# A change to a kernel

A Trainium2 kernel in raw Bass. Each change is traced through the code before it is run; then its result is given, and at the end why.

## The inputs

From the reference program:

~~~python
D_MODEL = 1024
BATCH = 1
SEQ = 256
DEPTH = 2
DEC_BATCH = 8
DEC_SEQ = 4
PAST_LEN = 256
PAGE_SIZE = 128
HEAD_DIM = 64
H_A = 8
H_B = 8
KV_B = 2
G_B = H_B // KV_B
H_IDX = 8
D_IDX = 64
MOBA_BLOCK = 256
MOBA_TOPK = 3
DSA_TOPK = 256
NUM_BUCKETS = 32
MAX_DISTANCE = 128
D_CONV = D_MODEL
CONV_W = 3
N_GROUPS = 4
EXPERTS_PER_GROUP = 8
N_EXPERTS = N_GROUPS * EXPERTS_PER_GROUP
EXPERT_TOPK = 2
D_EXPERT = D_MODEL // 2
EXPERT_ROWS = 128
MOBA_Q_CHUNK = 32
DSA_Q_CHUNK = 128
LN_EPS = 1e-5
N_ATTN_LAYERS = (DEPTH + 1) // 2
N_CONV_LAYERS = DEPTH // 2
ATTN_COLS = (H_A * HEAD_DIM, H_A * HEAD_DIM, H_A * HEAD_DIM,
             H_B * HEAD_DIM, KV_B * HEAD_DIM, KV_B * HEAD_DIM,
             H_IDX * D_IDX, D_IDX, H_IDX)
ATTN_SPLITS = tuple(int(s) for s in np.cumsum(ATTN_COLS)[:-1])
ATTN_IN = sum(ATTN_COLS)
ATTN_OUT = (H_A + H_B) * HEAD_DIM
kernel_name = 'hybrid_moba_dsa_shortconv_hmoe_step'
F32 = jnp.float32
~~~

The reference program's inputs, by name, type and shape:

~~~text
x_prompt: float32 [1, 256, 1024]
x_sample: float32 [8, 4, 1024]
cache_k_a: float32 [1, 20, 128, 8, 64]
cache_v_a: float32 [1, 20, 128, 8, 64]
cache_k_b: float32 [1, 20, 128, 2, 64]
cache_v_b: float32 [1, 20, 128, 2, 64]
cache_k_idx: float32 [1, 20, 128, 64]
state_conv: float32 [1, 8, 2, 1024]
page_table: int32 [8, 2]
rel_bias: float32 [32, 16]
w_attn_in: float32 [1, 1024, 2888]
w_attn_out: float32 [1, 1024, 1024]
w_conv_in: float32 [1, 1024, 3072]
conv_w: float32 [1, 3, 1024]
w_conv_out: float32 [1, 1024, 1024]
w_router_group: float32 [2, 1024, 4]
b_router_group: float32 [2, 4]
w_router_expert: float32 [2, 1024, 32]
b_router_expert: float32 [2, 32]
w_exp_gate: float32 [2, 32, 1024, 512]
w_exp_up: float32 [2, 32, 1024, 512]
w_exp_down: float32 [2, 32, 512, 1024]
ln_g: float32 [2, 2, 1024]
ln_b: float32 [2, 2, 1024]
~~~

## The kernel

This version passes the check below. Parts that the changes do not touch are left out, as marked.

~~~python
import math
from contextlib import ExitStack
import numpy as np
import concourse.bass as bass
from concourse import mybir
F32 = mybir.dt.float32
I32 = mybir.dt.int32
U32 = mybir.dt.uint32
ALU = mybir.AluOpType
ACT = mybir.ActivationFunctionType
AX = mybir.AxisListType
D = 1024
DC = D // 128
SEQ = 256
DEC_B, DEC_T = 8, 4
NS = DEC_B * DEC_T
NTOK = SEQ + NS
TILES = [(0, 128), (128, 128), (256, NS)]
STEPS = (0, 2, 1)
# ... lines 20 to 22 left out
PAST, PAGE = 256, 128
N_PAGES = PAST // PAGE
NK_S = PAST + DEC_T
HD, HA, HB, KVB, HI = 64, 8, 8, 2, 8
HEADS = HA + HB
TOPK_P = 64
TOPK_S = 65
ROUNDS_P = TOPK_P // 8
ROUNDS_S = -(-TOPK_S // 8)
PADS_S = ROUNDS_S * 8 - TOPK_S
IDX_SCALE = 1.0 / math.sqrt(64 * HI)
QK_SCALE = 1.0 / math.sqrt(HD)
# ... lines 35 to 43 left out
QA, KA, QB, KB, QI, KI, KBS = 0, 4, 8, 12, 13, 17, 18
PROJ = ([(0, 128 * c, 128, QI + c, None, None) for c in range(4)]
# ... lines 46 to 51 left out
P_KI, P_IDX, P_VA, P_KB, P_END = 5, 8, 18, 24, 27
P_MOBA = 19
PROJ_END = [sum(1 for p in PROJ if p[0] <= k) for k in range(len(W_BLOCKS))]
C_ID, C_TRI, C_ONE, C_IOTA, C_STAY = 0, 128, 256, 384, 512
# ... lines 56 to 86 left out
def build_in(nc, t, ctx):
# ... lines 88 to 104 left out
    SLOT = 3 * DC * FE
# ... lines 106 to 109 left out
    X = common(3, D)
    XT = common(DC, NTOK)
# ... lines 112 to 129 left out
    WOUT, V, KTOK = slot0(DC, D), slot0(3, 648), slot0(3, 704)
    att = region(S0 + SLOT, TOTAL)
    WIN = [att(DC, 512) for _ in range(3)]
    att_rest = region(S0 + 2 * SLOT, TOTAL)
    QKVT, BM = att_rest(19, NTOK), att_rest(17, 256)
    PB, COMB = att_rest(5, 256), att_rest(4, 256)
    YT = XT
    sample = region(S0 + SLOT, S0 + SLOT + 3 * 4096)
# ... lines 138 to 145 stand in the diff
    work = region(WORK, S0)
    PTB, SELM, ACC, RELU = work(2, 2, 128), work(2, 256), work(2, 256), work(4, 256)
    YA = RELU
    SBIAS, SMASK, PS4, SCS = work(2, NK_S), work(NK_S), work(4, NK_S), work(NK_S + PADS_S)
    AC = work(C_END - C_STAY)
    TAB, RB = work(TABLE_W), work(17)
    MX, SUM, RIN = work(32), work(32), work(32)
    SMX, SSUM, SRIN, MX8, WVT, WV, WM, PGT, PN = work(4), work(4), work(4), work(8), work(8), work(2), work(2, 32), work(16), work(4, 32)
    REP, PAT, HM, NEW, OH = (AC[:, a - C_STAY:b - C_STAY] for a, b in (
# ... lines 155 to 170 left out
    bank = [ctx.enter_context(nc.psum_tensor(f"bank{i}", [128, 512], F32)) for i in range(8)]
    SHIFTS = 16
# ... lines 173 to 178 left out
    ld_const, ld_x, ld_small, ld_rb, ld_ln, ld_pt, ld_wout = (sem("ld_" + n) for n in ("const", "x", "small", "rb", "ln", "pt", "wout"))
# ... lines 180 to 183 left out
    xT_psum, xT_evac, proj_psum, proj_evac = (sem(n) for n in ("xT_psum", "xT_evac", "proj_psum", "proj_evac"))
    ktok_psum, ktok_evac = sem("ktok_psum"), sem("ktok_evac")
    idx_psum, idx_relu, idx_acc, sel_ready, comb_ready = (sem(n) for n in ("idx_psum", "idx_relu", "idx_acc", "sel_ready", "comb_ready"))
    att_S, att_scored, att_exp, att_p, att_T, att_Tevac, att_O, att_Oevac = (
        sem("att_" + n) for n in ("S", "scored", "exp", "p", "T", "Tevac", "O", "Oevac"))
    ld_k = [sem(f"ld_k{k}") for k in range(3)]
    ld_v, ld_v_pool = sem("ld_v"), sem("ld_v_pool")
    kt_psum, kt_evac, k_new, q_zero, q_cut, smp_S, smp_Sevac, smp_relu = (
        sem(n) for n in ("kt_psum", "kt_evac", "k_new", "q_zero", "q_cut", "smp_S", "smp_Sevac", "smp_relu"))
    w_psum, w_mat, sc_psum, sc_mask, rep_psum = (sem(n) for n in ("w_psum", "w_mat", "sc_psum", "sc_mask", "rep_psum"))
    smp_scored, smp_exp, smp_p, smp_T, smp_Tevac, smp_O, smp_cut, smp_yT, smp_y = (
        sem("smp_" + n) for n in ("scored", "exp", "p", "T", "Tevac", "O", "cut", "yT", "y"))
# ... lines 196 to 210 left out
    more = [{n: sem(f"more{i}_{n}") for n in ("scat", "w", "tok", "gath", "T", "Tevac", "gu", "silu", "h", "hT", "hTe", "dn", "y", "st", "more")} for i in range(DEPTH)]
    def linker(eng, own):
        n = [0]
        def link(ins):
            n[0] += 1
            ins.then_inc(own, 1)
            eng.wait_ge(own, n[0])
        return link
    def wait(eng, s, value):
        if isinstance(value, int) and value <= 0:
            return
        eng.wait_ge(s, value)
# ... lines 223 to 228 left out
        before = sum(1 for e in range(layer * NE) if slot_of(0, e) == slot_of(layer, u))
        return 16 * (before + 2 * i + u // 3 + 1)
    def store_count(layer, e):
        return 32 * (layer * (NE // NYO) + e // NYO + 1)
    NOWHERE = 4096
    NPAIR = NE // 2
    def row_loads(layer, q):
        return 16 * (layer * (NPAIR // 2) + q // 2 + 1)
    def ygath_count(layer, j):
# ... lines 238 to 243 stand in the diff
    k_caches = [(t["cache_k_a"].rearrange(pages), 0, 512), (t["cache_k_b"].rearrange(pages), 512, 128),
                (t["cache_k_idx"].rearrange("l p t d -> (l p) t d"), 640, 64)]
    v_caches = [(t["cache_v_a"].rearrange(pages), 0, 512), (t["cache_v_b"].rearrange(pages), 512, 128)]
    n_phys = k_caches[0][0].shape[0]
    def load_batch(eng, b, caches, buf, done):
        for pg in range(N_PAGES):
            page = eng.value_load(PGT[0:1, b * N_PAGES + pg:b * N_PAGES + pg + 1].bitcast(I32), min_val=0, max_val=n_phys - 1)
            for cache, lo, n in caches:
                eng.dma_start(buf[:, pg, lo:lo + n], cache[page]).then_inc(done, 16)
# ... lines 253 to 257 left out
    def _(sp):
# ... lines 259 to 261 left out
        sp.dma_start(X[:, 0:2, :], t["x_prompt"][0].rearrange("(t p) d -> p t d", p=128)).then_inc(ld_x, 16)
        sp.dma_start(X[0:NS, 2, :], t["x_sample"].rearrange("b t d -> (b t) d")).then_inc(ld_x, 16)
        for k, (lo, n) in enumerate(W_BLOCKS):
            if k >= 3:
                sp.wait_ge(proj_psum, PROJ_END[k - 3])
            sp.dma_start(WIN[k % 3][:, :, 0:n], w_in[:, :, lo:lo + n]).then_inc(ld_win[k % 3], 16)
# ... lines 268 to 272 left out
        sp.wait_ge(proj_evac, len(PROJ))
        sp.dma_start(t["new_v_a_prompt"].rearrange(flat).rearrange(tiled, p=128), V[:, 0:2, 0:512]).then_inc(st_rows, 16)
        sp.dma_start(t["new_v_b_prompt"].rearrange(flat).rearrange(tiled, p=128), V[:, 0:2, 512:640]).then_inc(st_rows, 16)
        sp.dma_start(t["new_v_a_sample"].rearrange(flat), V[0:NS, 2, 0:512]).then_inc(st_rows, 16)
        sp.dma_start(t["new_v_b_sample"].rearrange(flat), V[0:NS, 2, 512:640]).then_inc(st_rows, 16)
        sp.wait_ge(ld_pt, 16)
        for b in range(2):
            load_batch(sp, b, k_caches, KRAW[b], ld_k[b])
            load_batch(sp, b, v_caches, VRAW[b], ld_v)
        sp.wait_ge(ktok_evac, 6)
        sp.dma_start(t["new_k_a_prompt"].rearrange(flat).rearrange(tiled, p=128), KTOK[:, 0:2, 0:512]).then_inc(st_rows, 16)
        sp.dma_start(t["new_k_b_prompt"].rearrange(flat).rearrange(tiled, p=128), KTOK[:, 0:2, 512:640]).then_inc(st_rows, 16)
        sp.dma_start(t["new_k_idx_prompt"].rearrange("l b t d -> (l b t) d").rearrange(tiled, p=128), KTOK[:, 0:2, 640:704]).then_inc(st_rows, 16)
        sp.dma_start(t["new_k_a_sample"].rearrange(flat), KTOK[0:NS, 2, 0:512]).then_inc(st_rows, 16)
        sp.dma_start(t["new_k_b_sample"].rearrange(flat), KTOK[0:NS, 2, 512:640]).then_inc(st_rows, 16)
        sp.dma_start(t["new_k_idx_sample"].rearrange("l b t d -> (l b t) d"), KTOK[0:NS, 2, 640:704]).then_inc(st_rows, 16)
# ... lines 289 to 295 stand in the diff
            load_batch(sp, b, v_caches, VRAW[b], ld_v)
        sp.wait_ge(st_rows, 160)
        def load_gate_up(layer, e):
            i, u = e // 6, e % 6
            k = slot_of(layer, u)
            if e >= 3:
# ... lines 302 to 344 left out
        def load_conv(half, parts=range(3)):
            for part in parts:
                lo = part * D + half * 512
                sp.dma_start(WC[3 * half + part], w_cv[:, :, lo:lo + 512]).then_inc(ld_wc[half], 16)
# ... lines 349 to 368 left out
        for j, i in enumerate(STEPS):
            lo, n = TILES[i]
            sp.wait_ge(ln_done, 9 + j + 1)
            out = t["y_prompt"][0, lo:lo + n] if n == 128 else t["y_sample"].rearrange("b t d -> (b t) d")
            sp.dma_start(out, X[0:n, i, :]).then_inc(st_out, 16)
        sp.wait_ge(st_out, 80)
    @block.gpsimd
    def _(pool):
        nc.gpsimd.memset(ZERO.bitcast(I32), NTOK).then_inc(zero_set, 1)
# ... lines 378 to 381 left out
        nc.gpsimd.tensor_scalar(TOKF, TOKI.bitcast(I32), float(-NOWHERE), None, ALU.add).then_inc(zero_set, 1)
# ... lines 383 to 393 left out
        pool.wait_ge(st_tab, 32)
        for a in range(128 // SHIFTS):
            rows = slice(SHIFTS * a, SHIFTS * (a + 1))
            pool.dma_start(BM[rows], skew(DIST0 - 128 - SHIFTS * a, [[pitch - 1, SHIFTS], [TABLE_W, 17], [1, 256]])).then_inc(ld_bias, 16)
        for q in range(4):
            for g in range(2):
# ... lines 400 to 407 stand in the diff
                pool.wait_ge(ld_bias, 16 * N_BIAS)
            pool.wait_ge(sel_ready, qt + 1)
# ... lines 410 to 426 stand in the diff
                pool.wait_ge(ln_stat, 3 * k + j + 1)
                nc.gpsimd.tensor_tensor(RSTD[0:n, i:i + 1], VE[0:n, i:i + 1], NEGH[0:n], ALU.pow).then_inc(ln_rstd, 1)
        def experts(layer):
            base = NE * layer
            s = more[layer]
            pool.wait_ge(ln_done, 6 * layer + 3)
# ... lines 433 to 435 left out
            for q in range(NPAIR):
                Q = NPAIR * layer + q
                pool.wait_ge(ix_ready, Q + 1)
                wait(pool, xg_T, Q - 1)
                pool.indirect_dma_start(
                    out=XROW[:, q % 2, :], out_offset=None, in_=xrows_d[layer],
                    in_offset=bass.IndirectOffsetOnAxis(ap=IDXG[:, q % 2:q % 2 + 1].bitcast(I32), axis=0),
                    bounds_check=NTOK - 1, oob_is_err=False).then_inc(xr_ld[q % 2], 16)
# ... lines 444 to 447 left out
            with pool.If(full > 0):
# ... lines 449 to 454 left out
                with pool.Fori(1, PASSES) as r:
                    with pool.Fori(0, NE) as e:
# ... lines 457 to 461 left out
                        pool.indirect_dma_start(
                            out=XG[0:CAP, :], out_offset=None, in_=xrows_d[layer],
                            in_offset=bass.IndirectOffsetOnAxis(ap=IDXC[0:CAP, 0:1].bitcast(I32), axis=0),
                            bounds_check=NTOK - 1, oob_is_err=False).then_inc(s["gath"], 16)
# ... lines 466 to 493 left out
    def _(act):
        def copy(out, in_):
            return nc.scalar.copy(out, in_)
# ... lines 497 to 500 left out
        act.dma_start(PGT[0:1, :].bitcast(I32), t["page_table"].rearrange("(o b) n -> o (b n)", o=1)).then_inc(ld_pt, 16)
        def evac_xT(k, steps=range(3)):
            for j in steps:
                lo, n = TILES[STEPS[j]]
# ... lines 505 to 508 left out
        def route(layer):
            for j, i in enumerate(STEPS):
                lo, rows = TILES[i]
                act.wait_ge(ln_done, 6 * layer + j + 1)
                act.dma_start(xrows_d[layer][lo:lo + rows], X[0:rows, i, :]).then_inc(st_x, 16)
# ... lines 514 to 521 left out
        copy(TAB[0:17, :], bank[7][0:17, 0:TABLE_W]).then_inc(tab_sb, 1)
        act.wait_ge(tab_sb, 1)
        for lo, n in ((0, 16), (16, 1)):
            act.dma_start(table_d[:, lo:lo + n, :].rearrange("p h n -> h p n"),
                          TAB[lo:lo + n, :].unsqueeze(1).to_broadcast([n, SHIFTS, TABLE_W])).then_inc(st_tab, 16)
        evac_xT(0)
        def evac_proj(g):
            _, _, n, chunk, tile, col = PROJ[g]
            act.wait_ge(proj_psum, g + 1)
            src = bank[proj_bank(g)]
            if (tile, n) == (2, 512):
                for r in range(4):
                    last = copy(V[0:NS, 2, n // 4 * r:n // 4 * (r + 1)], src[NS * r:NS * r + NS, 0:n // 4])
                last.then_inc(proj_evac, 1)
            elif chunk is None:
                rows = TILES[tile][1]
                copy(V[0:rows, tile, col:col + n], src[0:rows, 0:n]).then_inc(proj_evac, 1)
            elif chunk == KB:
                copy(QKVT[:, KB, :], src[:, 0:NTOK])
                copy(QKVT[0:64, KBS, :], src[64:128, 0:NTOK])
                copy(QKVT[64:128, KBS, :], src[0:64, 0:NTOK]).then_inc(proj_evac, 1)
            elif chunk == KI:
                copy(QKVT[0:64, KI, :], src[0:64, 0:NTOK])
                copy(QKVT[64:128, KI, :], src[0:64, 0:NTOK]).then_inc(proj_evac, 1)
            else:
                copy(QKVT[:, chunk, :], src[:, 0:NTOK]).then_inc(proj_evac, 1)
        def relu_idx(i):
            n = 128 * (i // HI + 1)
            act.wait_ge(idx_psum, i + 1)
            wait(act, idx_acc, i - 3)
            nc.scalar.activation(RELU[:, i % 4, 0:n], bank[i % 4][:, 0:n], ACT.Relu).then_inc(idx_relu, 1)
        def exps(u):
            n = 128 * (u % 2 + 1)
            act.wait_ge(att_scored, u + 1)
            nc.scalar.activation(PB[:, u % NP, 0:n], PB[:, u % NP, 0:n], ACT.Exp, bias=MX[:, u:u + 1], scale=-1.0,
                                 accum_out=SUM[:, u:u + 1]).then_inc(att_exp, 1)
# ... lines 558 to 564 stand in the diff
                exps(u + AHEAD)
# ... lines 566 to 572 stand in the diff
                relu_idx(2 * (g - P_IDX))
                relu_idx(2 * (g - P_IDX) + 1)
        act.wait_ge(idx_acc, 2 * HI)
        for u in range(AHEAD):
            exps(u)
        for k in range(P_END - P_MOBA):
# ... lines 579 to 600 stand in the diff
                nc.scalar.activation(PS4[:, j, :], PS4[:, j, :], ACT.Exp, bias=SMX[:, j:j + 1],
                                     accum_out=SSUM[:, j:j + 1]).then_inc(smp_exp, 1)
            for j in js:
                act.wait_ge(smp_T, j + 1)
                copy(PT[:, j, :, :], bank[2 + j % 2][:, 0:384].rearrange("p (a b) -> p a b", b=128)).then_inc(smp_Tevac, 1)
        for mixer in range(2):
            act.wait_ge(smp_yT, mixer + 1)
            copy(YT[:, 4 * mixer:4 * mixer + 4, SEQ:NTOK],
                 bank[4 + mixer][:, 0:4 * NS].rearrange("p (c n) -> p c n", c=4)).then_inc(smp_y, 1)
        def experts(layer):
            base = NE * layer
            def store(row0, table, y, done):
                for h in range(2):
                    act.dma_start(table[bass.ds(row0, CAP), 512 * h:512 * h + 512], y[CAP * h:CAP * h + CAP]).then_inc(done, 16)
            def gathered(i, v):
# ... lines 616 to 618 left out
                wait(act, gu_psum, 2 * Q - 2)
                for half in range(2):
                    last = copy(XGT[v][:, 4 * half:4 * half + 4, :],
                                bank[half][:, 0:8 * CAP].rearrange("p (c n) -> p c n", c=4))
                last.then_inc(xg_evac, 1)
            def output(i, u):
# ... lines 625 to 627 left out
                wait(act, st_y[b], store_count(layer, e) - 32)
                copy(YO[0:2 * CAP, b, :], bank[6 + k][0:2 * CAP, :]).then_inc(y_evac, 1)
                act.wait_ge(y_evac, E + 1)
                store(e * CAP, yslot_d[layer], YO[0:2 * CAP, b, :], st_y[b])
            def step(i, u, before, nxt):
                E, k = base + number(i, u), u % 2
                act.wait_ge(gu_psum, E + 1)
                wait(act, ht_T, E - 1)
# ... lines 636 to 642 left out
            for i, (_, n) in enumerate(TILES):
                nc.scalar.activation(X[0:n, i, :], X[0:n, i, :], ACT.Copy, scale=ALPHA).then_inc(x_alpha, 1)
# ... lines 645 to 652 left out
            with act.If(full > 0):
                with act.Fori(1, PASSES) as r:
                    with act.Fori(0, NE) as e:
                        n = (r - 1) * NE + e
                        act.wait_ge(s["T"], n + 1)
                        copy(XGT[0][:, :, 0:CAP], bank[0][:, 0:DC * CAP].rearrange("p (c n) -> p c n", c=DC)).then_inc(s["Tevac"], 1)
# ... lines 659 to 662 left out
                        copy(YO[0:2 * CAP, 0, :], bank[6][0:2 * CAP, :]).then_inc(s["y"], 1)
# ... lines 664 to 673 left out
        copy(SCT, bank[7][:, 0:DC * 19].rearrange("p (c n) -> p c n", c=DC)).then_inc(cv_in, 1)
        evac_xT(2)
        for j in range(DC):
            k = j % 2
            act.wait_ge(cv_psum, 3 * j + 1)
            wait(act, cv_u, j - 1)
            copy(HSB[:, k, :], bank[3 * k][:, 0:NTOK]).then_inc(cv_h, 1)
        act.wait_ge(cv_lT, 1)
        copy(ULT[0:18, 0:512], bank[6][0:18, :])
        copy(ULT[0:18, 512:D], bank[7][0:18, :]).then_inc(cv_lsb, 1)
# ... lines 684 to 686 left out
    def _(dve):
        link = linker(dve, dve_own)
        V_ = nc.vector
        V_.memset(RB[0:33, :], 0.0).then_inc(rb_set, 1)
        dve.wait_ge(rb_set, 1)
        V_.memset(RB[32:33, :], NEG).then_inc(rb_zero, 1)
        def evac_ktok(g):
            dve.wait_ge(ktok_psum, g + 1)
# ... lines 695 to 701 stand in the diff
            acc, w = ACC[:, qt, 0:n], V[:, qt, 640 + h:641 + h]
            dve.wait_ge(idx_relu, i + 1)
            if h == 0:
                V_.tensor_scalar(acc, RELU[:, i % 4, 0:n], w, None, ALU.mult).then_inc(idx_acc, 1)
            else:
                V_.scalar_tensor_tensor(acc, RELU[:, i % 4, 0:n], w, acc, ALU.mult, ALU.add).then_inc(idx_acc, 1)
            dve.wait_ge(idx_acc, i + 1)
        dve.wait_ge(ld_bias, 16 * N_BIAS)
        def select_top(scores, rounds, rows):
            for _ in range(rounds):
                link(V_.max(MX8[0:rows, :], scores))
                link(V_.match_replace(scores, MX8[0:rows, :], scores, TAKEN))
        def select_prompt(r):
            qt = r // ROUNDS_P
            n = 128 * (qt + 1)
            acc = ACC[:, qt, 0:n]
            if r % ROUNDS_P == 0:
                link(V_.scalar_tensor_tensor(acc, acc, IDX_SCALE, BM[:, 16, 128:256] if qt == 0 else BM[:, 16, :], ALU.mult, ALU.add))
            select_top(acc, 1, 128)
            if r % ROUNDS_P == ROUNDS_P - 1:
                V_.tensor_scalar(SELM[:, qt, 0:n], acc, TAKEN / 2, NEG, ALU.is_ge, ALU.mult).then_inc(sel_ready, 1)
        def score(u):
            h, qt = u // 2, u % 2
            n = 128 * (qt + 1)
            dve.wait_ge(att_S, u + 1)
            wait(dve, att_T, u - NP + 1)
            if h < HA:
                bias = BM[:, h, 128:256] if qt == 0 else BM[:, h, :]
            else:
                dve.wait_ge(comb_ready, u - 2 * HA + 1)
                bias = COMB[:, u % 4, 0:n]
            V_.tensor_tensor_reduce(PB[:, u % NP, 0:n], bank[S_BANKS[u % NSB]][:, 0:n], bias, -QK_SCALE, 3e38,
                                    ALU.add, ALU.min, MX[:, u:u + 1]).then_inc(att_scored, 1)
        def norm(u):
            n = 128 * (u % 2 + 1)
# ... lines 737 to 775 stand in the diff
            link(V_.reciprocal(SRIN[:, j:j + 1], SSUM[:, j:j + 1]))
            link(V_.tensor_scalar(PS4[:, j, :], PS4[:, j, :], SRIN[:, j:j + 1], None, ALU.mult))
            V_.tensor_tensor(PN[:, j, :].rearrange("p (b q) -> p b q", b=DEC_B),
                             PS4[:, j, PAST:NK_S].unsqueeze(1).to_broadcast([128, DEC_B, DEC_T]),
                             NEW[:, 32 * g:32 * g + 32].rearrange("p (b q) -> p b q", b=DEC_B), ALU.mult).then_inc(smp_p, 1)
        norm_sample(0)
        norm_sample(1)
        dve.wait_ge(sc_psum, 1)
        V_.memset(SCS[0:NS, NK_S:NK_S + PADS_S], -TAKEN)
        link(V_.scalar_tensor_tensor(SCS[0:NS, 0:NK_S], bank[7][0:NS, 0:NK_S], IDX_SCALE, SMASK[0:NS, :], ALU.mult, ALU.add))
        select_top(SCS[0:NS, :], ROUNDS_S, NS)
        V_.tensor_scalar(SMASK[0:NS, :], SCS[0:NS, 0:NK_S], TAKEN / 2, NEG, ALU.is_ge, ALU.mult).then_inc(sc_mask, 1)
        mask = HM.unsqueeze(2).to_broadcast([128, 8, HD])
        for g in range(2):
            dve.wait_ge(smp_O, g + 1)
            V_.tensor_tensor(OM[:, 0, g, :].rearrange("p (h d) -> p h d", h=HA),
                             bank[4 + g][:, :].rearrange("p (h d) -> p h d", h=HA), mask, ALU.mult).then_inc(smp_cut, 1)
        dve.wait_ge(smp_Sevac, 2)
        for g in range(2):
            dve.wait_ge(rep_psum, g + 1)
            link(V_.tensor_tensor_reduce(PS4[:, 2 + g, :], bank[6 + g][:, 0:NK_S], PS4[:, 2 + g, :], QK_SCALE, -3e38,
                                         ALU.add, ALU.max, SMX[:, 2 + g:3 + g]))
            V_.tensor_scalar(SMX[:, 2 + g:3 + g], SMX[:, 2 + g:3 + g], -1.0, None, ALU.mult).then_inc(smp_scored, 1)
# ... lines 799 to 808 left out
        def norm_rows(k, j):
# ... lines 810 to 815 left out
            V_.tensor_scalar(VE[0:n, i:i + 1], MV[0:n, i, 1:2], EPS, None, ALU.add).then_inc(ln_stat, 1)
# ... lines 817 to 819 left out
            V_.scalar_tensor_tensor(x, x, RSTD[0:n, i:i + 1], LNP[0:n, 1, :], ALU.mult, ALU.add).then_inc(ln_done, 1)
# ... lines 821 to 832 left out
        def choose(layer, j):
# ... lines 834 to 842 left out
            V_.tensor_scalar(GT[0:n, 0:1], TOP8[0:n, 0:1], -1.0, None, ALU.mult).then_inc(ro_top, 1)
# ... lines 844 to 851 left out
            V_.tensor_scalar(GT[0:n, 1:2], TOP8[0:n, 0:1], -1.0, None, ALU.mult).then_inc(ro_top, 1)
# ... lines 853 to 855 left out
            V_.tensor_tensor(HOT[0:n, i, :], HOTK[0:n, 2 * i, :], HOTK[0:n, 2 * i + 1, :], ALU.add).then_inc(ro_hot, 1)
# ... lines 857 to 863 left out
        def choose_rows(layer, i, v):
            q = 3 * i + v
            Q = NE // 2 * layer + q
            if not (isinstance(q, int) and q == 0):
                dve.wait_ge(oh_ready, Q)
                V_.tensor_scalar(SLOTQ, SLOTQ, float(-2 * CAP), None, ALU.add).then_inc(oh_slot, 1)
            dve.wait_ge(oh_slot, Q + 1)
            v = q % 2
            wait(dve, ix_psum, Q - 1)
# ... lines 873 to 880 left out
        def find_rows(layer, q):
            Q = NPAIR * layer + q
            dve.wait_ge(ix_psum, Q + 1)
            wait(dve, xr_ld[q % 2], row_loads(layer, q) - 16)
            V_.tensor_scalar(IDXG[:, q % 2:q % 2 + 1].bitcast(I32), bank[q % 2][:, 0:1], float(NOWHERE), None,
                             ALU.add).then_inc(ix_ready, 1)
# ... lines 887 to 924 left out
        def experts(layer):
            base = NE * layer
            def hidden(i, u, q):
# ... lines 928 to 930 left out
                V_.tensor_tensor(h, h, bank[2 + k][CAP:2 * CAP, :], ALU.mult).then_inc(h_done, 1)
# ... lines 932 to 934 left out
                wait(dve, dn_psum, E - 1)
# ... lines 936 to 943 left out
            with dve.If(full > 0):
                with dve.Fori(1, PASSES) as r:
                    with dve.Fori(0, NE) as e:
                        n = (r - 1) * NE + e
                        dve.wait_ge(s["silu"], n + 1)
                        V_.tensor_tensor(HID[CAP:2 * CAP, 0, :], HID[CAP:2 * CAP, 0, :], bank[2][CAP:2 * CAP, :], ALU.mult).then_inc(s["h"], 1)
# ... lines 950 to 954 left out
            for j, i in enumerate(STEPS):
# ... lines 956 to 958 left out
                for k in range(2):
                    dve.wait_ge(ygath[2 * j % 4 + k], ygath_count(layer, 2 * j + k))
                    V_.scalar_tensor_tensor(x, YG[0:n, 2 * j % 4 + k, :], GATE[0:n, 2 * i + k:2 * i + k + 1], x,
                                            ALU.mult, ALU.add).then_inc(y_used, 1)
# ... lines 963 to 969 left out
        for j in range(DC):
# ... lines 971 to 978 left out
            V_.tensor_tensor(us[:, :, 2:6], HSB[:, k, SEQ:NTOK].rearrange("p (b q) -> p b q", b=DEC_B),
                             gate_c[:, SEQ:NTOK].rearrange("p (b q) -> p b q", b=DEC_B), ALU.mult).then_inc(cv_u, 1)
# ... lines 981 to 989 left out
            V_.tensor_tensor(ZT[:, j, :], CB[:, k, :], bank[3 * k + 1][:, 0:NTOK], ALU.mult).then_inc(cv_z, 1)
# ... lines 991 to 993 left out
    def _(pe):
        mm = nc.tensor.matmul
        def tr(out, in_, n):
            return nc.tensor.transpose(out, in_, ID[0:n, 0:n] if n is not None else ID[CAP:2 * CAP, CAP:2 * CAP])
        pe.wait_ge(ld_const, 32)
        pe.wait_ge(ld_rb, 16)
        mm(bank[7][0:17, 0:TABLE_W], RB[0:33, :], OH[0:33, :], start=True, stop=True).then_inc(tab_psum, 1)
        def transpose_x(k, steps=range(3)):
            for j in steps:
                i = STEPS[j]
                n = TILES[i][1]
                for half in range(2):
                    m = 6 * k + 2 * j + half
                    wait(pe, xT_evac, m - 1)
# ... lines 1008 to 1014 left out
        def project_in(g):
            load, lo, n, chunk, tile, _ = PROJ[g]
            if g == 0 or PROJ[g - 1][0] != load:
                pe.wait_ge(ld_win[load % 3], 16 * (load // 3 + 1))
            wait(pe, proj_evac, g - 3 if g < P_MOBA else g - 1)
            w = WIN[load % 3][:, :, lo:lo + n]
            out = bank[proj_bank(g)]
            for c in range(DC):
                if (tile, n) == (2, 512):
                    for r in range(4):
                        last = mm(out[NS * r:NS * r + NS, 0:n // 4], XT[:, c, SEQ:NTOK], w[:, c, n // 4 * r:n // 4 * (r + 1)],
                                  start=c == 0, stop=c == DC - 1)
                elif chunk is None:
                    tok, rows = TILES[tile]
                    last = mm(out[0:rows, 0:n], XT[:, c, tok:tok + rows], w[:, c, :], start=c == 0, stop=c == DC - 1)
                else:
                    last = mm(out[0:n, 0:NTOK], w[:, c, :], XT[:, c, :], start=c == 0, stop=c == DC - 1)
# ... lines 1032 to 1039 stand in the diff
            else:
                tr(out[0:n, 0:128], QKVT[:, KB, lo:lo + n], 128)
                last = tr(out[0:n, 128:192], QKVT[0:64, KI, lo:lo + n], 64)
            last.then_inc(ktok_psum, 1)
        def index_scores(i):
            qt, h = i // HI, i % HI
            p, n = 64 * (h % 2), 128 * (qt + 1)
            wait(pe, idx_relu, i - 3)
            mm(bank[i % 4][:, 0:n], QKVT[p:p + 64, QI + h // 2, 128 * qt:128 * qt + 128], QKVT[p:p + 64, KI, 0:n],
               start=True, stop=True).then_inc(idx_psum, 1)
        def scores(u):
            h, qt = u // 2, u % 2
            n, p = 128 * (qt + 1), 64 * (h % 2)
            if h < HA:
                q, k = QA + h // 2, KA + h // 2
            else:
                b = h - HA
                q, k = QB + b // 2, KB if b % 2 == b // (HB // KVB) else KBS
            wait(pe, att_scored, u - NSB + 1)
            mm(bank[S_BANKS[u % NSB]][:, 0:n], QKVT[p:p + 64, q, 128 * qt:128 * qt + 128], QKVT[p:p + 64, k, 0:n],
# ... lines 1060 to 1076 stand in the diff
        def unit(u):
            if u + AHEAD == 2 * HA:
                pe.wait_ge(proj_evac, P_KB)
            if u + AHEAD < 2 * HEADS:
                scores(u + AHEAD)
            transpose_p(u)
            if u >= 1:
                if u - 1 == 2 * HA:
                    pe.wait_ge(proj_evac, P_END)
                values(u - 1)
        for g in range(P_MOBA):
            project_in(g)
            if g == P_IDX:
                pe.wait_ge(proj_evac, P_KI)
            if P_IDX <= g < P_IDX + HI:
# ... lines 1092 to 1097 stand in the diff
        for k in range(P_END - P_MOBA):
# ... lines 1099 to 1112 stand in the diff
                for r in range(4):
                    last = mm(bank[4][NS * r:NS * r + NS, 0:D // 4], feat[:, c, lo:lo + NS],
                              w[:, c, D // 4 * r:D // 4 * (r + 1)], start=c == 0, stop=c == DC - 1)
            last.then_inc(op_psum, 1)
        def project(i, half, feat, w, chunks=range(DC)):
            lo, n = TILES[i]
            for c in chunks:
                rows = YA[:, c, lo:lo + n] if feat is YT and c < 4 and lo < SEQ else feat[:, c, lo:lo + n]
                last = mm(bank[2 * i + half][0:n, :], rows, w[:, c, 512 * half:512 * half + 512],
# ... lines 1122 to 1159 stand in the diff
            last = mm(bank[7][0:NS, 0:NK_S], WM[:, g, :], RIS[g], start=g == 0, stop=g == 1)
        last.then_inc(sc_psum, 1)
        def transpose_sample(j):
            pe.wait_ge(smp_p, j + 1)
            for kt in range(2):
                tr(bank[2 + j % 2][:, 128 * kt:128 * kt + 128], PS4[:, j, 128 * kt:128 * kt + 128], 128)
            tr(bank[2 + j % 2][0:NS, 256:384], PN[:, j, :], 128).then_inc(smp_T, 1)
        def values_sample(mixer, g, lo, n):
            for kt in range(3):
                for r in range(4):
                    rows = slice(32 * r, 32 * r + 32)
                    v = VRAW[4 * g + r][:, kt, lo:lo + n] if kt < 2 else V[0:NS, 2, lo:lo + n]
                    p = PT[:, 2 * mixer + g, kt, rows] if kt < 2 else PT[0:NS, 2 * mixer + g, 2, rows]
                    last = mm(bank[4 + 2 * mixer + g][rows, 0:n], p, v, start=kt == 0, stop=kt == 2)
            last.then_inc(smp_O, 1)
        def to_tokens(mixer):
            pe.wait_ge(smp_cut, 2 * mixer + 2)
            for c in range(4):
                for g in range(2):
# ... lines 1179 to 1184 stand in the diff
        for g in range(2):
            pe.wait_ge(ld_v, 16 * 2 * N_PAGES * 2 * (g + 1))
            pe.wait_ge(ld_v_pool, 16 * 2 * N_PAGES * 4)
            values_sample(0, g, 0, 512)
            if g == 0:
                pe.wait_ge(ld_wout, 16)
                project(0, 0, YT, WOUT)
        pe.wait_ge(sc_mask, 1)
        for g in range(2):
            mm(bank[6 + g][:, 0:NK_S], REP[0:NS, 128 * g:128 * g + 128], SMASK[0:NS, :], start=True, stop=True).then_inc(rep_psum, 1)
        to_tokens(0)
        project(0, 1, YT, WOUT, range(0, 4))
        for j in range(2, 4):
            transpose_sample(j)
        pe.wait_ge(smp_Tevac, 4)
        for g in range(2):
            values_sample(1, g, 512, 128)
        project(0, 1, YT, WOUT, range(4, DC))
# ... lines 1203 to 1211 left out
        def ranks(layer, j):
            pe.wait_ge(ro_hot, 3 * layer + j + 1)
            out, (_, n) = bank[RK_BANKS[j]], TILES[STEPS[j]]
            for q in range(j):
                rows = TILES[STEPS[q]][1]
                mm(out[0:n, 0:NE], ONE[0:rows, 0:n], HOT[0:rows, STEPS[q], :], start=q == 0, stop=False)
            last = mm(out[0:n, 0:NE], TRI[0:n, 0:n], HOT[0:n, STEPS[j], :], start=j == 0, stop=True)
            if j == 2:
                for q in range(3):
                    rows = TILES[STEPS[q]][1]
# ... lines 1222 to 1239 left out
        def experts(layer):
            base = NE * layer
            def chunk(x, c):
# ... lines 1243 to 1266 left out
            def gathered(q):
                Q = NPAIR * layer + q
                pe.wait_ge(xr_ld[q % 2], row_loads(layer, q))
                wait(pe, xg_evac, Q)
# ... lines 1271 to 1274 left out
            def output(i, u):
                E, k, s = base + number(i, u), u % 2, slot_of(layer, u)
                pe.wait_ge(ht_evac, E + 1)
                wait(pe, y_evac, E - 1)
                pe.wait_ge(ld_wd[s], slot_loads(layer, i, u))
                down(HT[:, k, :, :], WD[s], bank[6 + k]).then_inc(dn_psum, 1)
            def step(i, u, before):
# ... lines 1282 to 1284 left out
                wait(pe, h_done, E - 1)
# ... lines 1286 to 1387 left out
~~~

## The check

Each version is built for the chip and then run in the instruction-level simulator with its race detector on. The run must end, and the outputs must be finite and agree with the reference within bounds. A version can fail by a data race, a semaphore race, a deadlock, NaN or inf, wrong values, a read of memory that it has not written, or a refusal by the build. The simulator fills memory that was never written with NaN and refuses most reads of bytes that still belong to an earlier tile.

## Change 1, to the kernel above

~~~diff
--- before.py
+++ after.py
@@ -138,8 +138,8 @@
     KRAW = [sample(N_PAGES, 704) for _ in range(2)]
     KTB = [sample(6, NK_S) for _ in range(2)]
     over_bm = region(S0 + 2 * SLOT + 19 * NTOK, TOTAL)
-    VRAW = [sample(N_PAGES, 640) for _ in range(2)] + [over_bm(N_PAGES, 640) for _ in range(4)] + [a[:, :, 0:640] for a in KRAW]
     KRAW.append(over_bm(N_PAGES, 704))
+    VRAW = [sample(N_PAGES, 640) for _ in range(2)] + [over_bm(N_PAGES, 640) for _ in range(4)] + [a[:, :, 0:640] for a in KRAW[0:2]]
     OM = region(S0 + SLOT + 2 * N_PAGES * 704, S0 + 2 * SLOT)(2, 2, 512)
     QAS, QBS, QIS, PT = sample(4, DEC_B, 32), sample(DEC_B, 32), sample(DEC_B, 32), sample(4, 3, 128)
     RIS = [sample(NK_S) for _ in range(2)]
@@ -238,6 +238,11 @@
         return 16 * (layer * (2 if j % 4 < 2 else 1) + j // 4 + 1)
     AHEAD, NP, NSB = 2, 5, 2
     S_BANKS = (0, 1)
+    def t_bank(u):
+        return 2 + u % 2 if u < 2 * HA else 2
+    def o_bank(u):
+        return 4 + (u // 4) % 2 if u < 2 * HA else 3
+    KEY_BANK = 7
     def proj_bank(g):
         return 4 + g % 4 if g < P_MOBA else 6 + g % 2
     pages = "l p t h d -> (l p) t (h d)"
@@ -289,7 +294,7 @@
         for b in range(2, DEC_B):
             wait(sp, kt_psum, 3 * (b - 2))
             if b == 2:
-                sp.wait_ge(att_Oevac, HEADS // 2)
+                sp.wait_ge(att_scored, 2 * HA)
             load_batch(sp, b, k_caches, KRAW[b % 3], ld_k[b % 3])
         for b in range(6, DEC_B):
             sp.wait_ge(kt_psum, 3 * (b + 1))
@@ -400,8 +405,7 @@
                 pool.dma_start(SBIAS[32 * q:32 * q + 32, g, :],
                                skew(DIST0 - PAST + 8 * g * TABLE_W, [[TABLE_W, 8], [pitch - 1, 4], [1, NK_S]])).then_inc(ld_bias, 16)
         pool.dma_start(SMASK[0:NS, :], skew(DIST0 - PAST + 16 * TABLE_W, [[0, 8], [pitch - 1, 4], [1, NK_S]])).then_inc(ld_bias, 16)
-        pool.wait_ge(proj_evac, len(PROJ))
-        for u in range(2 * HB):
+        def combine_mask(u):
             h, qt = HA + u // 2, u % 2
             n = 128 * (qt + 1)
             if u == 0:
@@ -410,17 +414,24 @@
             wait(pool, att_scored, 2 * HA + u - 3)
             nc.gpsimd.tensor_tensor(COMB[:, u % 4, 0:n], BM[:, h, 256 - n:256] if qt == 0 else BM[:, h, 0:n],
                                     SELM[:, qt, 0:n], ALU.add).then_inc(comb_ready, 1)
-        for b in range(DEC_B):
+        def new_keys(b):
             lo = SEQ + DEC_T * b
             wait(pool, smp_S, b - 1)
             nc.gpsimd.tensor_copy(KTB[b % 2][:, 0:4, PAST:NK_S], QKVT[:, KA:KA + 4, lo:lo + DEC_T])
             nc.gpsimd.tensor_copy(KTB[b % 2][:, 4, PAST:NK_S], QKVT[:, KB, lo:lo + DEC_T])
             nc.gpsimd.tensor_copy(KTB[b % 2][0:64, 5, PAST:NK_S], QKVT[0:64, KI, lo:lo + DEC_T]).then_inc(k_new, 1)
-            if b == 1:
-                pool.wait_ge(ld_pt, 16)
-                pool.wait_ge(att_Oevac, HEADS // 2)
-                for v in range(2, 6):
-                    load_batch(pool, v, v_caches, VRAW[v], ld_v_pool)
+        for u in range(4):
+            combine_mask(u)
+        pool.wait_ge(proj_evac, P_END)
+        for b in range(DEC_B):
+            new_keys(b)
+            for u in (4 + 2 * b, 5 + 2 * b):
+                if u < 2 * HB:
+                    combine_mask(u)
+        pool.wait_ge(ld_pt, 16)
+        pool.wait_ge(att_Oevac, HEADS // 2)
+        for v in range(2, 6):
+            load_batch(pool, v, v_caches, VRAW[v], ld_v_pool)
         def rstd(k):
             for j, i in enumerate(STEPS):
                 n = TILES[i][1]
@@ -558,7 +569,7 @@
         def evac_T(u):
             act.wait_ge(att_T, u + 1)
             wait(act, att_O, u - 1)
-            copy(PTB[:, u % 2, 0:u % 2 + 1, :], bank[2 + u % 2][:, 0:128 * (u % 2 + 1)].rearrange("p (a b) -> p a b", b=128)).then_inc(att_Tevac, 1)
+            copy(PTB[:, u % 2, 0:u % 2 + 1, :], bank[t_bank(u)][:, 0:128 * (u % 2 + 1)].rearrange("p (a b) -> p a b", b=128)).then_inc(att_Tevac, 1)
         def unit(u):
             evac_T(u)
             if u + AHEAD < 2 * HEADS:
@@ -566,7 +577,7 @@
             if u % 4 == 3:
                 act.wait_ge(att_O, u + 1)
                 y = YA[:, u // 4, :] if u < 2 * HA else YT[:, u // 4, 0:SEQ]
-                copy(y, bank[4 + (u // 4) % 2][:, 0:SEQ]).then_inc(att_Oevac, 1)
+                copy(y, bank[o_bank(u)][:, 0:SEQ]).then_inc(att_Oevac, 1)
         for g in range(P_MOBA):
             evac_proj(g)
             if P_IDX <= g < P_IDX + HI:
@@ -579,22 +590,27 @@
             evac_proj(P_MOBA + k)
             unit(2 * k)
             unit(2 * k + 1)
-        for u in range(2 * HA, 2 * HEADS):
-            unit(u)
+        def evac_keys(b, j):
+            wait(act, smp_S, b - 1)
+            act.wait_ge(kt_psum, 3 * b + j + 1)
+            src = bank[KEY_BANK][:, :].rearrange("p (a b) -> p a b", b=128)
+            if j < 2:
+                copy(KTB[b % 2][:, 0:4, 128 * j:128 * j + 128], src).then_inc(kt_evac, 1)
+            else:
+                copy(KTB[b % 2][:, 4, 0:PAST], src[:, 0:2, :])
+                copy(KTB[b % 2][0:64, 5, 0:PAST], src[0:64, 2:4, :]).then_inc(kt_evac, 1)
+        def relu_sample(g):
+            act.wait_ge(smp_S, 4 * g + 4)
+            nc.scalar.activation(RIS[g], bank[6][:, 0:NK_S], ACT.Relu).then_inc(smp_relu, 1)
         for b in range(DEC_B):
-            wait(act, smp_S, b - 1)
-            for j in range(3):
-                g = 3 * b + j
-                act.wait_ge(kt_psum, g + 1)
-                src = bank[g % 4][:, :].rearrange("p (a b) -> p a b", b=128)
-                if j < 2:
-                    copy(KTB[b % 2][:, 0:4, 128 * j:128 * j + 128], src).then_inc(kt_evac, 1)
-                else:
-                    copy(KTB[b % 2][:, 4, 0:PAST], src[:, 0:2, :])
-                    copy(KTB[b % 2][0:64, 5, 0:PAST], src[0:64, 2:4, :]).then_inc(kt_evac, 1)
-            if b % 4 == 3:
-                act.wait_ge(smp_S, b + 1)
-                nc.scalar.activation(RIS[b // 4], bank[6][:, 0:NK_S], ACT.Relu).then_inc(smp_relu, 1)
+            unit(2 * HA + 2 * b)
+            evac_keys(b, 0)
+            unit(2 * HA + 2 * b + 1)
+            evac_keys(b, 1)
+            if b == 4:
+                relu_sample(0)
+            evac_keys(b, 2)
+        relu_sample(1)
         for js in ((0, 1), (2, 3)):
             for j in js:
                 act.wait_ge(smp_scored, j + 1)
@@ -695,7 +711,7 @@
             i, part = g // 2, g % 2
             n = TILES[i][1]
             lo, cols = (0, 512) if part == 0 else (512, 192)
-            V_.tensor_copy(KTOK[0:n, i, lo:lo + cols], bank[6 + g % 2][0:n, 0:cols]).then_inc(ktok_evac, 1)
+            V_.tensor_copy(KTOK[0:n, i, lo:lo + cols], bank[4 + g % 3][0:n, 0:cols]).then_inc(ktok_evac, 1)
         for i in range(2 * HI):
             qt, h = i // HI, i % HI
             n = 128 * (qt + 1)
@@ -737,39 +753,49 @@
             dve.wait_ge(att_exp, u + 1)
             link(V_.reciprocal(RIN[:, u:u + 1], SUM[:, u:u + 1]))
             V_.tensor_scalar(PB[:, u % NP, 0:n], PB[:, u % NP, 0:n], RIN[:, u:u + 1], None, ALU.mult).then_inc(att_p, 1)
+        def weigh_heads():
+            dve.wait_ge(w_psum, 1)
+            for g in range(2):
+                link(V_.tensor_tensor(WVT, bank[3][:, 8 * g:8 * g + 8], HM, ALU.mult))
+                link(V_.tensor_reduce(WV[:, g:g + 1], WVT, AX.X, ALU.add))
+                V_.tensor_scalar(WM[:, g, :], PAT[:, 32 * g:32 * g + 32], WV[:, g:g + 1], None, ALU.mult).then_inc(w_mat, 1)
+        def cut_queries():
+            dve.wait_ge(proj_evac, P_END)
+            V_.memset(QAS, 0.0)
+            V_.memset(QBS, 0.0).then_inc(q_zero, 1)
+            dve.wait_ge(q_zero, 1)
+            for h in range(HA):
+                p, c = 64 * (h % 2), h // 2
+                kv = 64 * (h // (HB // KVB))
+                def cut(lo, chunk):
+                    return QKVT[lo:lo + 64, chunk, SEQ:NTOK].rearrange("p (b q) -> p b q", b=DEC_B)
+                V_.tensor_copy(QAS[p:p + 64, c, :, 4 * h:4 * h + 4], cut(p, QA + c))
+                V_.tensor_copy(QBS[kv:kv + 64, :, 4 * h:4 * h + 4], cut(p, QB + c))
+                last = V_.tensor_copy(QIS[0:64, :, 4 * h:4 * h + 4], cut(p, QI + c))
+            last.then_inc(q_cut, 1)
+        def bias_sample(g):
+            dve.wait_ge(smp_S, 4 * g + 4)
+            link(V_.tensor_tensor_reduce(PS4[:, g, :], bank[4][:, 0:NK_S], SBIAS[:, 0, :], QK_SCALE, -3e38,
+                                         ALU.add, ALU.max, SMX[:, g:g + 1]))
+            V_.tensor_scalar(SMX[:, g:g + 1], SMX[:, g:g + 1], -1.0, None, ALU.mult).then_inc(smp_scored, 1)
+            V_.tensor_tensor(PS4[:, 2 + g, :], bank[5][:, 0:NK_S], SBIAS[:, 1, :], ALU.add).then_inc(smp_Sevac, 1)
         for r in range(2 * ROUNDS_P):
             select_prompt(r)
+        weigh_heads()
         for u in range(AHEAD):
             score(u)
         for u in range(2 * HEADS):
             norm(u)
             if u + AHEAD < 2 * HEADS:
                 score(u + AHEAD)
-            if u % 2 == 1 and u > 2 * HA and (u - 2 * HA) // 2 < 6:
-                evac_ktok((u - 2 * HA) // 2)
-        V_.memset(QAS, 0.0)
-        V_.memset(QBS, 0.0).then_inc(q_zero, 1)
-        dve.wait_ge(q_zero, 1)
-        for h in range(HA):
-            p, c = 64 * (h % 2), h // 2
-            kv = 64 * (h // (HB // KVB))
-            def cut(lo, chunk):
-                return QKVT[lo:lo + 64, chunk, SEQ:NTOK].rearrange("p (b q) -> p b q", b=DEC_B)
-            V_.tensor_copy(QAS[p:p + 64, c, :, 4 * h:4 * h + 4], cut(p, QA + c))
-            V_.tensor_copy(QBS[kv:kv + 64, :, 4 * h:4 * h + 4], cut(p, QB + c))
-            last = V_.tensor_copy(QIS[0:64, :, 4 * h:4 * h + 4], cut(p, QI + c))
-        last.then_inc(q_cut, 1)
-        dve.wait_ge(w_psum, 1)
-        for g in range(2):
-            link(V_.tensor_tensor(WVT, bank[7][:, 8 * g:8 * g + 8], HM, ALU.mult))
-            link(V_.tensor_reduce(WV[:, g:g + 1], WVT, AX.X, ALU.add))
-            V_.tensor_scalar(WM[:, g, :], PAT[:, 32 * g:32 * g + 32], WV[:, g:g + 1], None, ALU.mult).then_inc(w_mat, 1)
-        for g in range(2):
-            dve.wait_ge(smp_S, 4 * g + 4)
-            link(V_.tensor_tensor_reduce(PS4[:, g, :], bank[4][:, 0:NK_S], SBIAS[:, 0, :], QK_SCALE, -3e38,
-                                         ALU.add, ALU.max, SMX[:, g:g + 1]))
-            V_.tensor_scalar(SMX[:, g:g + 1], SMX[:, g:g + 1], -1.0, None, ALU.mult).then_inc(smp_scored, 1)
-            V_.tensor_tensor(PS4[:, 2 + g, :], bank[5][:, 0:NK_S], SBIAS[:, 1, :], ALU.add).then_inc(smp_Sevac, 1)
+            if u == 2 * HA - 1:
+                cut_queries()
+            if 2 * HA <= u < 2 * HA + 2:
+                for g in range(3):
+                    evac_ktok(3 * (u - 2 * HA) + g)
+            if u == 2 * HA + 9:
+                bias_sample(0)
+        bias_sample(1)
         def norm_sample(j):
             g = j % 2
             dve.wait_ge(smp_exp, j + 1)
@@ -1032,8 +1058,8 @@
             last.then_inc(proj_psum, 1)
         def keys_to_tokens(g):
             (lo, n), part = TILES[g // 2], g % 2
-            wait(pe, ktok_evac, g - 1)
-            out = bank[6 + g % 2]
+            wait(pe, ktok_evac, g - 2)
+            out = bank[4 + g % 3]
             if part == 0:
                 for c in range(4):
                     last = tr(out[0:n, 128 * c:128 * c + 128], QKVT[:, KA + c, lo:lo + n], 128)
@@ -1060,17 +1086,17 @@
                start=True, stop=True).then_inc(att_S, 1)
         def transpose_p(u):
             pe.wait_ge(att_p, u + 1)
-            wait(pe, att_Tevac, u - 1)
+            wait(pe, att_Tevac, u - 1 if u < 2 * HA else u)
             for kt in range(u % 2 + 1):
-                last = tr(bank[2 + u % 2][:, 128 * kt:128 * kt + 128], PB[:, u % NP, 128 * kt:128 * kt + 128], 128)
+                last = tr(bank[t_bank(u)][:, 128 * kt:128 * kt + 128], PB[:, u % NP, 128 * kt:128 * kt + 128], 128)
             last.then_inc(att_T, 1)
         def values(u):
             h, qt = u // 2, u % 2
             pe.wait_ge(att_Tevac, u + 1)
             if u % 4 == 0:
-                wait(pe, att_Oevac, u // 4 - 1)
+                wait(pe, att_Oevac, u // 4 - 1 if u <= 2 * HA else u // 4)
             col = 64 * h if h < HA else 512 + 64 * ((h - HA) // (HB // KVB))
-            out = bank[4 + (h // 2) % 2][64 * (h % 2):64 * (h % 2) + 64, 128 * qt:128 * qt + 128]
+            out = bank[o_bank(u)][64 * (h % 2):64 * (h % 2) + 64, 128 * qt:128 * qt + 128]
             for kt in range(qt + 1):
                 last = mm(out, V[:, kt, col:col + 64], PTB[:, u % 2, kt, :], start=kt == 0, stop=kt == qt)
             last.then_inc(att_O, 1)
@@ -1092,6 +1118,9 @@
                 index_scores(2 * (g - P_IDX))
                 index_scores(2 * (g - P_IDX) + 1)
         pe.wait_ge(idx_relu, 2 * HI)
+        for g in range(2):
+            last = mm(bank[3][:, 8 * g:8 * g + 8], REP[0:NS, 128 * g:128 * g + 128], V[0:NS, 2, 640:648], start=True, stop=True)
+        last.then_inc(w_psum, 1)
         pe.wait_ge(proj_evac, P_VA - 2)
         for u in range(AHEAD):
             scores(u)
@@ -1099,14 +1128,53 @@
             project_in(P_MOBA + k)
             if k == 0:
                 pe.wait_ge(proj_evac, P_VA)
+                pe.wait_ge(w_mat, 2)
             unit(2 * k)
             unit(2 * k + 1)
+        def transpose_keys(b, j):
+            pe.wait_ge(ld_k[b % 3], 16 * 3 * N_PAGES * (b // 3 + 1))
+            wait(pe, kt_evac, 3 * b + j)
+            out = bank[KEY_BANK]
+            if j < 2:
+                for c in range(4):
+                    last = tr(out[:, 128 * c:128 * c + 128], KRAW[b % 3][:, j, 128 * c:128 * c + 128], 128)
+            else:
+                for pg in range(N_PAGES):
+                    tr(out[:, 128 * pg:128 * pg + 128], KRAW[b % 3][:, pg, 512:640], 128)
+                    last = tr(out[0:64, 256 + 128 * pg:384 + 128 * pg], KRAW[b % 3][:, pg, 640:704], 128)
+            last.then_inc(kt_psum, 1)
+        def scores_sample(b):
+            pe.wait_ge(kt_evac, 3 * b + 3)
+            pe.wait_ge(k_new, b + 1)
+            if b == 0:
+                pe.wait_ge(q_cut, 1)
+                pe.wait_ge(ktok_evac, 6)
+            if b == 4:
+                pe.wait_ge(smp_Sevac, 1)
+                pe.wait_ge(smp_relu, 1)
+            rows = slice(32 * (b % 4), 32 * (b % 4) + 32)
+            for c in range(4):
+                mm(bank[4][rows, 0:NK_S], QAS[:, c, b, :], KTB[b % 2][:, c, :], start=c == 0, stop=c == 3)
+            mm(bank[5][rows, 0:NK_S], QBS[:, b, :], KTB[b % 2][:, 4, :], start=True, stop=True)
+            mm(bank[6][rows, 0:NK_S], QIS[0:64, b, :], KTB[b % 2][0:64, 5, :], start=True, stop=True).then_inc(smp_S, 1)
         pe.wait_ge(proj_evac, P_END)
-        for u in range(2 * HA, 2 * HEADS):
-            unit(u)
-            if u % 2 == 1 and (u - 2 * HA) // 2 < 6:
-                keys_to_tokens((u - 2 * HA) // 2)
+        for b in range(DEC_B):
+            unit(2 * HA + 2 * b)
+            if b == 0:
+                pe.wait_ge(att_Oevac, HA // 2)
+                for g in range(3):
+                    keys_to_tokens(g)
+            transpose_keys(b, 0)
+            unit(2 * HA + 2 * b + 1)
+            if b == 0:
+                for g in range(3, 6):
+                    keys_to_tokens(g)
+            transpose_keys(b, 1)
+            if b > 0:
+                scores_sample(b - 1)
+            transpose_keys(b, 2)
         values(2 * HEADS - 1)
+        scores_sample(DEC_B - 1)
         def project_small(feat, w):
             lo = TILES[2][0]
             for c in range(DC):
@@ -1122,38 +1190,7 @@
                           start=c == 0, stop=c == DC - 1)
             if half == 1 and chunks[-1] == DC - 1:
                 last.then_inc(op_psum, 1)
-        pe.wait_ge(att_Oevac, HEADS // 2)
-        for g in range(2):
-            last = mm(bank[7][:, 8 * g:8 * g + 8], REP[0:NS, 128 * g:128 * g + 128], V[0:NS, 2, 640:648], start=True, stop=True)
-        last.then_inc(w_psum, 1)
-        pe.wait_ge(q_cut, 1)
-        def transpose_keys(b):
-            pe.wait_ge(ld_k[b % 3], 16 * 3 * N_PAGES * (b // 3 + 1))
-            for j in range(3):
-                g = 3 * b + j
-                wait(pe, kt_evac, g - 3)
-                if j < 2:
-                    for c in range(4):
-                        last = tr(bank[g % 4][:, 128 * c:128 * c + 128], KRAW[b % 3][:, j, 128 * c:128 * c + 128], 128)
-                else:
-                    for pg in range(N_PAGES):
-                        tr(bank[g % 4][:, 128 * pg:128 * pg + 128], KRAW[b % 3][:, pg, 512:640], 128)
-                        last = tr(bank[g % 4][0:64, 256 + 128 * pg:384 + 128 * pg], KRAW[b % 3][:, pg, 640:704], 128)
-                last.then_inc(kt_psum, 1)
-        transpose_keys(0)
-        for b in range(DEC_B):
-            if b + 1 < DEC_B:
-                transpose_keys(b + 1)
-            pe.wait_ge(kt_evac, 3 * b + 3)
-            pe.wait_ge(k_new, b + 1)
-            if b == 4:
-                pe.wait_ge(smp_Sevac, 1)
-                pe.wait_ge(smp_relu, 1)
-            rows = slice(32 * (b % 4), 32 * (b % 4) + 32)
-            for c in range(4):
-                mm(bank[4][rows, 0:NK_S], QAS[:, c, b, :], KTB[b % 2][:, c, :], start=c == 0, stop=c == 3)
-            mm(bank[5][rows, 0:NK_S], QBS[:, b, :], KTB[b % 2][:, 4, :], start=True, stop=True)
-            mm(bank[6][rows, 0:NK_S], QIS[0:64, b, :], KTB[b % 2][0:64, 5, :], start=True, stop=True).then_inc(smp_S, 1)
+        pe.wait_ge(kt_evac, 3 * DEC_B)
         pe.wait_ge(smp_relu, 2)
         pe.wait_ge(w_mat, 2)
         for g in range(2):
@@ -1179,6 +1216,7 @@
                     last = mm(bank[4 + mixer][:, NS * c:NS * c + NS], OM[:, mixer, g, 128 * c:128 * c + 128],
                               PAT[:, 32 * g:32 * g + 32], start=g == 0, stop=g == 1)
             last.then_inc(smp_yT, 1)
+        pe.wait_ge(att_Oevac, HEADS // 2)
         for j in range(2):
             transpose_sample(j)
         pe.wait_ge(smp_Tevac, 2)
~~~

### Trace

1. Hunks in order.
- KRAW[2] moves to the front of `over_bm`. VRAW[2..5] follow it.
- New bank maps `t_bank`, `o_bank` and `KEY_BANK = 7`.
- SP's gate for KRAW[2] changes from att_Oevac 8 to att_scored 16.
- Pool: COMB production is interleaved with `new_keys`, and the V loads go last.
- ACT: T and O evacuations use the new maps. Key evacuations and sample relu are interleaved with units 16..31.
- DVE: ktok reads banks 4..6. `weigh_heads` (bank 3), `cut_queries` and `bias_sample(0)` come earlier.
- PE: ktok banks, T/O waits, w_psum in bank 3, `transpose_keys(b, j)` and `scores_sample` are interleaved with the units. The old tail block is removed, and an att_Oevac 8 wait is added before `transpose_sample`.

2. KRAW[2] over BM. It takes 2*704 = 1408 words, which is BM heads 0 to 5.5. Does anything still read them at att_scored 16? `score(u)` for u < 16 reads BM[:, h] with h < 8, and all 16 are done by then. `combine_mask` reads heads 8 and up, from word 2048. Closed by `sp.wait_ge(att_scored, 2 * HA)`. VRAW[2..5] end at 1408 + 5120 = 6528 words, the same total as before. They cover the rest of BM, PB and part of COMB. Pool loads them after att_Oevac 8, which follows values(31) and so every PB and COMB read.

3. w_psum in bank 3. The last index user is i = 15, bank 3, and `pe.wait_ge(idx_relu, 2 * HI)` precedes the new matmuls. The operand V[0:NS, 2, 640:648] is an index-weight projection. PROJ itself is partly left out, but P_KI = 5 and P_IDX = 8 place those weights before entry 8, and `project_in(18)` already waited for proj_evac 15. The next bank 3 writer is transpose_p(1), after `pe.wait_ge(w_mat, 2)`. DVE issues `weigh_heads` before score(0) and needs only w_psum, so there is no cycle. HM is ordered through PE's ld_const wait and w_psum.

4. `cut_queries` at DVE u = 15 writes QAS, QBS and QIS over WIN. It waits for proj_evac P_END = 27, so WIN's readers are done. Can 27 arrive? ACT's evac_proj(26) comes before its unit(14). PE's project_in(26) comes after unit(13), which needs att_p 14. DVE has passed norm(15) here, so the count arrives.

5. ktok. PE unit(16) runs values(15), so att_O reaches 16. ACT unit(15) then evacuates and att_Oevac is 4. PE's `pe.wait_ge(att_Oevac, HA // 2)` passes and ktok 0..2 go to banks 4, 5, 6. g = 3 goes to bank 4 after ktok_evac 1, which is g = 0 read out. DVE reads 0..2 after score(18) and 3..5 after score(19). Both scores are issued by PE in units 16 and 17, ahead of the matching ktok groups, so this closes.

6. T and O banks from u = 16. transpose_p(17) uses bank 2 after att_Tevac 17, so 16 was read out. values(16) uses bank 3, whose last user was transpose 15; att_Tevac 17 covers it. values(20) waits for att_Oevac 5, the group 16..19. Banks are safe; the liveness of that group is traced next.

7. Trip b = 0.
PE: unit(16), ktok 0..2, keys(0,0), unit(17), ktok 3..5, keys(0,1) on kt_evac 1, keys(0,2) on kt_evac 2.
ACT: unit(16), evac_keys(0,0), unit(17), evac_keys(0,1), evac_keys(0,2).
17 % 4 is 1, so ACT has no att_O group wait. kt_evac reaches 3. The trip completes.

8. Trip b = 1 on PE:
- unit(18): scores(20), transpose 18, values(17). att_O becomes 18.
- transpose_keys(1,0): waits kt_evac 3, met.
- unit(19): scores(21), transpose 19, values(18). att_O becomes 19.
- transpose_keys(1,1): waits kt_evac 4, met once ACT has done evac_keys(1,0).
- scores_sample(0): kt_evac 3, k_new 1, q_cut 1, ktok_evac 6, all reachable.
- transpose_keys(1,2): `wait(pe, kt_evac, 3 * b + j)` is kt_evac 5.

9. Trip b = 1 on ACT: unit(18), evac_keys(1,0) making kt_evac 4, then unit(19). In unit(19) come evac_T(19) and exps(21). Then `if u % 4 == 3:` holds (19 = 4*4 + 3), so `act.wait_ge(att_O, u + 1)` is att_O 20. Only after that come the O copy and evac_keys(1,1), which would make kt_evac 5.

10. Who makes att_O 20? Each `values(u)` adds one, so the twentieth is values(19). PE's unit calls `values(u - 1)`, so values(19) is inside unit(20), the first item of trip b = 2. That follows transpose_keys(1,2) in PE's program. Could another engine or an earlier call raise it? The only direct call is `values(2 * HEADS - 1)` after the loop, and only PE's `values` increments att_O. The cycle is therefore:
- PE at transpose_keys(1,2) needs kt_evac 5, from ACT's evac_keys(1,1);
- ACT inside unit(19) needs att_O 20, from PE's unit(20).
Each queue issues in its program order, so neither proceeds.

11. Does the old loop show the same shape? There PE's units 16..31 ran consecutively and key transposes began only after att_Oevac 8. ACT's att_O 20 could be met by unit(20) with no intervening kt_evac wait. The MOBA part interleaves projections: project_in(21) waits for proj_evac 20, raised by evac_proj(20) before ACT's unit(2), so it does not cross the group wait in unit(3). Only the new key interleaving with one bank closes a loop.

12. Remaining places before that stop. Pool's new_keys(0) and new_keys(1) need no smp_S; they follow proj_evac P_END and write columns 256:260, apart from ACT's columns. COMB slot 0 is rewritten by combine_mask(4) after att_scored 17, when score(16) has read it. KEY_BANK 7 last held projection g = 25, evacuated by P_END. KRAW[0] and KRAW[1] are waited for in full: 3 caches * 2 pages * 16 = 96. No race appears on the way.

13. `bias_sample(0)` at DVE u = 25 needs smp_S 4, from scores_sample(3) in PE's trip b = 4, which follows unit(25). It is never reached, because trip b = 1 stops first.

14. Weighing: the printed waits give a two-engine cycle at b = 1, independent of timing or data. Build legality and space show no change for the worse, and no race is found before it. The forecast is a hang: PE waiting for kt_evac 5, ACT for att_O 20, with DVE, Pool and SP then starved behind them.

Verdict before the run: it deadlocks (chance of passing: 2 in 100).

### Result

The version deadlocked.

~~~text
DeadlockException: Deadlock detected!
simulate(): machine quiescent with 24 timeline(s) still parked — deadlock:
  core 0 I-1147: parked on SemWait { wait: SyncWait { sync_type: semaphore, id: 149, ant_name: Some("smp_S"), wait_mode: sem_ge_imm, wait_value: Some(2), wait_reg: None }, receive_overhead_ns: 35 }
  core 0 I-2083: parked on SemWait { wait: SyncWait { sync_type: semaphore, id: 137, ant_name: Some("att_O"), wait_mode: sem_ge_imm, wait_value: Some(20), wait_reg: None }, receive_overhead_ns: 8 }
  core 0 I-3494: parked on SemWait { wait: SyncWait { sync_type: semaphore, id: 131, ant_name: Some("att_S"), wait_mode: sem_ge_imm, wait_value: Some(23), wait_reg: None }, receive_overhead_ns: 11 }
  core 0 I-355: parked on SemWait { wait: SyncWait { sync_type: semaphore, id: 144, ant_name: Some("kt_psum"), wait_mode: sem_ge_imm, wait_value: Some(6), wait_reg: None }, receive_overhead_ns: 0 }
[cut]
~~~

## Trying a fix

Step 10 found it: ACT is I-2083, parked on att_O 20. SP's kt_psum 6, Pool's smp_S 2 and DVE's att_S 23 starve behind; PE's line is likely in the cut part. Units 23, 27 and 31 repeat the slip, so the O copy must follow evac_keys(b, 2).

~~~diff
--- before.py
+++ after.py
@@ -575,4 +575,7 @@
             if u + AHEAD < 2 * HEADS:
                 exps(u + AHEAD)
+            if u < 2 * HA:
+                evac_O(u)
+        def evac_O(u):
             if u % 4 == 3:
                 act.wait_ge(att_O, u + 1)
@@ -611,4 +614,5 @@
                 relu_sample(0)
             evac_keys(b, 2)
+            evac_O(2 * HA + 2 * b + 1)
         relu_sample(1)
         for js in ((0, 1), (2, 3)):
~~~

With kt_evac 6 already raised, PE reaches values(19) in unit(20) and att_O becomes 20; ACT then raises att_Oevac 5 before values(20) needs it in unit(21). Units 23 and 27 close alike, and values(31) follows transpose_keys(7, 2). No count or space changes. bias_sample(0) and relu_sample(0) get smp_S 4 in trip 4. A race in code the hang hid remains the main risk, a moderate one. Chance of passing: 85 in 100.

The patched version read memory that it had not written, or went out of bounds.

~~~text
RuntimeError: Attempt to read data for psum tensor bank2 (id: 3) accessed memory that's partially uninitialized
~~~

### A second try, on top of the first

The deadlock is gone and a fault it hid shows. The message names bank2 alone. Its printed sample reader is copy(PT[:, j, :, :], bank[2 + j % 2][:, 0:384]). transpose_sample(j) fills columns 0:256 on 128 partitions, but 256:384 only on rows 0:NS, which is 32. The old transpose_keys wrote 512 columns of bank[g % 4] and covered the rest; KEY_BANK = 7 removed that cover. Scores and transposes of P reach only 256 columns of bank 2, and the printed uses of bank 3 go no further; earlier left-out uses likely write no more. values_sample reads PT[0:NS, ..., 2, ...] only, so the copy must split: two full blocks, then NS rows of the third. That mends bank 3, j odd, and js (2, 3) as well.

~~~diff
--- before.py
+++ after.py
@@ -623,5 +623,6 @@
             for j in js:
                 act.wait_ge(smp_T, j + 1)
-                copy(PT[:, j, :, :], bank[2 + j % 2][:, 0:384].rearrange("p (a b) -> p a b", b=128)).then_inc(smp_Tevac, 1)
+                copy(PT[:, j, 0:2, :], bank[2 + j % 2][:, 0:256].rearrange("p (a b) -> p a b", b=128))
+                copy(PT[0:NS, j, 2, :], bank[2 + j % 2][0:NS, 256:384]).then_inc(smp_Tevac, 1)
         for mixer in range(2):
             act.wait_ge(smp_yT, mixer + 1)
~~~

Both copies now read exactly what the three transposes before smp_T wrote, and everything values_sample reads from PT is still written. The increment stays on the later ACT copy, the pattern evac_keys uses for its third group, so smp_Tevac still reaches 4. No space or order changes. What remains is a left-out reader that relied on the old key transposes in banks 0 to 3, or a race later on; project refills those banks for later stages. Chance of passing: 88 in 100.

The patched version passed the check.

The pass confirms the patched version in the simulator; it was not run on a chip. The deadlock is cured, but "must follow evac_keys(b, 2)" is false: following evac_keys(b, 1) is enough, so the order is slightly stricter than needed. The PT split drops rows that values_sample does not read, so no used value changes. It answers the check's rule on unwritten reads: in the printed code the dropped rows reach no output. That project refills banks 2 and 3 rests on left-out calls.

## Why change 1 failed

The rule comes from the code: each queue runs its own instructions in program order, and two queues stop when each waits for an increment that the other issues only later. The same waits would hang a chip. In the original kernel the branch `if u % 4 == 3:` was safe, because PE ran units 16 to 31 with no kt_evac wait between them.

The second rule comes from the check: every element that a copy such as the one into PT reads must have been written, even where the result goes unused.

The trace in hindsight. The forecast of a deadlock was right, and steps 8 to 10 decided it. One detail of step 11 is false: `evac_proj(g)` makes the count g + 1, so proj_evac 20 is raised by evac_proj(19), before ACT's unit(0), not by evac_proj(20). Its conclusion that the MOBA part does not cross the group wait in unit(3) still holds. The same step's "ran consecutively" is also not exact: in the old loop `keys_to_tokens` stood between some of the units 16 to 31, but it waits for DVE's ktok_evac, not for kt_evac. Step 3 rested partly on left-out PROJ lines for where the index weights are evacuated. The trace did not examine which rows of banks 2 and 3 the copy into PT reads; the run after the first try failed there. Its message names only bank2, and the pass after that copy alone was split bears the reader out. The patched version passed, so no race turned up in the lines that the hang had hidden.

To carry over. When work is interleaved into two in-order queues, list each queue's waits and increments for one trip in program order. Check in particular a wait whose producer lags by one call, such as `values(u - 1)`, against every new wait placed before that call. When writes move to another bank, also check whether a later read of the old bank takes in elements that only those writes had filled.
